# A change to a kernel

A Trainium2 kernel in Tile. Each change is traced through the code before it is run; then its result is given, and at the end why.

## The inputs

From the reference program:

~~~python
D_MODEL = 1024
BATCH = 1
SEQ = 256
DEPTH = 1
CHUNK = 64
CONV_K = 4
GDN_HEADS = D_MODEL // 128
GDN_DK = 128
GDN_DV = 128
GDN_QK = GDN_HEADS * GDN_DK
GDN_V = GDN_HEADS * GDN_DV
GDN_CONV_CH = 2 * GDN_QK + GDN_V
SSD_P = 64
SSD_HEADS = D_MODEL // SSD_P
SSD_G = 2
SSD_N = 128
SSD_INNER = SSD_HEADS * SSD_P
SSD_BC = SSD_G * SSD_N
SSD_CONV_CH = SSD_INNER + 2 * SSD_BC
MIX_WIDTH = GDN_V + SSD_INNER
IN_WIDTH = GDN_CONV_CH + GDN_V + 2 * GDN_HEADS + SSD_INNER + SSD_CONV_CH + SSD_HEADS
N_EXPERTS = 32
TOP_K = 4
D_FF = D_MODEL
SWIGLU_ALPHA = 1.702
SWIGLU_LIMIT = 7.0
EXPERT_BLOCK = 128
EPS = 1e-6
kernel_name = "hybrid_gdn_ssd_moe_adaln_block"
_first_inputs = setup_inputs
_narrow_inputs = setup_inputs
~~~

The reference program's inputs, by name, type and shape:

~~~text
x: float32 [1, 256, 1024]
c: float32 [1, 1024]
ada_w: float32 [1, 1024, 6144]
ada_b: float32 [1, 6144]
norm1_g: float32 [1, 1024]
norm2_g: float32 [1, 1024]
w_in: float32 [1, 1024, 6688]
gdn_conv_w: float32 [1, 4, 3072]
gdn_a_log: float32 [1, 8]
gdn_dt_bias: float32 [1, 8]
gdn_norm_g: float32 [1, 128]
ssd_conv_w: float32 [1, 4, 1536]
ssd_conv_b: float32 [1, 1536]
ssd_a_log: float32 [1, 16]
ssd_dt_bias: float32 [1, 16]
ssd_d: float32 [1, 16]
ssd_norm_g: float32 [1, 1024]
w_out: float32 [1, 2048, 1024]
router_w: float32 [1, 1024, 32]
router_b: float32 [1, 32]
moe_w_gu: float32 [1, 32, 1024, 2048]
moe_b_gu: float32 [1, 32, 2048]
moe_w_down: float32 [1, 32, 1024, 1024]
moe_b_down: float32 [1, 32, 1024]
final_g: float32 [1024]
~~~

## The kernel

This version passes the check below. Parts that the changes do not touch are left out, as marked.

~~~python
from contextlib import ExitStack
import concourse.bass as bass
import concourse.tile as tile
from concourse import mybir
from concourse._compat import with_exitstack
import concourse._compat as _compat
def _warn_once_fixed(msg, *args, **kwargs):
    pass
_compat.warn_once_per_call_stack = _warn_once_fixed
_compat.log.warn_once_per_call_stack = _warn_once_fixed
try:
    import concourse.bass as _b
    _b.log.warn_once_per_call_stack = _warn_once_fixed
except Exception:
    pass
FT = mybir.dt.float32
I32 = mybir.dt.int32
BF = mybir.dt.bfloat16
FR = mybir.dt.float32r
AF = mybir.ActivationFunctionType
OP = mybir.AluOpType
PSUM = bass.MemoryType.PSUM
AX = mybir.AxisListType
D = 1024
KT = D // 128
SEQ = 256
NH = 8
NS = 16
NE = 32
EPS = 1e-6
CAP = 64
RING = 5
RING2 = 12
@with_exitstack
def trunk_kernel(ctx: ExitStack, tc: tile.TileContext, x, c, ada_w, ada_b, norm1_g, norm2_g, w_in,
# ... lines 36 to 39 left out
    V, S, T, G = nc.vector, nc.scalar, nc.tensor, nc.gpsimd
    dbg = dbg or {}
    def dump(name, ap):
        if name in dbg:
            nc.gpsimd.dma_start(dbg[name], ap)
    const = ctx.enter_context(tc.tile_pool(name="const", bufs=1))
    ring = ctx.enter_context(tc.tile_pool(name="ring", bufs=RING))
    front = ExitStack()
    gd = front.enter_context(tc.tile_pool(name="gdn", bufs=1))
    fr = front.enter_context(tc.tile_pool(name="front", bufs=1))
    ps = front.enter_context(tc.tile_pool(name="psum", bufs=1, space=PSUM))
    def load(src, shape, pool=ring, rows=128):
        w = pool.tile([128, 2048], FT, name="w", tag="w")
        n = 1
        for s in shape:
            n *= s
        v = w[:, :n]
        if len(shape) == 2:
            v = v.rearrange("p (a b) -> p a b", a=shape[0])
        nc.sync.dma_start(v[:rows], src)
        return v
    def pmm():
        return ps.tile([128, 512], FT, name="mm", tag="mm", bufs=2)
    def pg():
        return ps.tile([128, 512], FT, name="g", tag="g", bufs=4)
    def piv():
        return ps.tile([128, 2, 512], FT, name="iv", tag="iv", bufs=1)
    def ts(t):
        return slice(t * 128, t * 128 + 128)
    crows = const.tile([8, 128], FT)
    nc.sync.dma_start(crows, c.rearrange("o (a p) -> (o a) p", p=128))
    ROW = {}
    def load_rows(tile_, col0, queue, what):
        r = 0
        for name, ap, n in what:
            queue.dma_start(tile_[r:r + n], ap.rearrange("o (a p) -> (o a) p", p=128))
            ROW[name] = col0 + r
            r += n
    rows = const.tile([56, 128], FT)
    load_rows(rows, 0, nc.sync, (("n1", norm1_g, 8), ("ab", ada_b, 48)))
    xt = const.tile([128, 2, D], FT)
    nc.scalar.dma_start(xt, x.rearrange("b (t p) d -> p (b t) d", p=128))
    ada_src = ada_w.rearrange("o (k p) n -> p (o k) n", p=128)
    win_src = w_in.rearrange("o (k p) n -> p (o k) n", p=128)
    wout_src = w_out.rearrange("o (k p) n -> p (o k) n", p=128)
    scratch = fr.tile([128, 2048], FT, name="scratch", tag="xT")
    taken = [0]
    def tmp(n, dt=FT):
        taken[0] += n
        v = scratch[:, taken[0] - n:taken[0]]
        return v if dt is FT else v.bitcast(dt)
    ji = tmp(128, I32)
    G.iota(ji, pattern=[[1, 128]], base=0, channel_multiplier=-1)
# ... lines 93 to 96 left out
    rows2 = const.tile([48, 128], FT)
    load_rows(rows2, 64, nc.gpsimd, (("n2", norm2_g, 8), ("scb", ssd_conv_b, 12), ("sng", ssd_norm_g, 8),
                                     ("gng", gdn_norm_g, 1), ("fg", final_g.rearrange("(o d) -> o d", o=1), 8)))
    wbd = const.tile([128, KT, 32], FT)
    nc.gpsimd.dma_start(wbd[:, :, 0:16], w_in[:, :, 4096:4112].rearrange("o (k p) n -> p (o k) n", p=128))
    nc.gpsimd.dma_start(wbd[:, :, 16:32], w_in[:, :, 6672:6688].rearrange("o (k p) n -> p (o k) n", p=128))
    prow = const.tile([1, 96], FT)
    r0 = 0
    PR = {}
# ... lines 106 to 114 left out
    rw = const.tile([128, KT, NE], FT)
    nc.gpsimd.dma_start(rw, router_w.rearrange("o (k p) e -> p (o k) e", p=128))
    ident = const.tile([128, 128], FT)
    V.tensor_scalar(ident, ji, 0.0, None, op0=OP.is_equal)
    incl = const.tile([128, 128], FT)
    V.tensor_scalar(incl, ji, 0.0, None, op0=OP.is_ge)
    after = const.tile([128, 128], FT)
    V.tensor_scalar(after, ji, 0.0, None, op0=OP.is_lt)
    before = const.tile([128, 128], FT)
    V.tensor_scalar(before, ji, 0.0, None, op0=OP.is_gt)
    ones = const.tile([128, 128], FT)
    V.memset(ones, 1.0)
    half = const.tile([128, 2, 128], FT)
# ... lines 128 to 130 left out
    colc = const.tile([128, 4], FT)
# ... lines 132 to 135 left out
    quarter = const.tile([128, 128], FT)
# ... lines 137 to 140 left out
    V.tensor_scalar(s64, pcol_i, 63, None, op0=OP.bitwise_and)
    x64 = tmp(64, I32)
    V.tensor_tensor(x64, l64, s64, op=OP.bitwise_xor)
    l64f = const.tile([128, 64], FT)
# ... lines 145 to 149 left out
    incl64 = const.tile([128, 64], FT)
    V.tensor_tensor(incl64, l64f, s64f, op=OP.is_ge)
    id64 = const.tile([128, 64], FT)
    V.tensor_tensor(id64, l64f, s64f, op=OP.is_equal)
    lt64 = tmp(64)
    V.tensor_tensor(lt64, l64f, s64f, op=OP.is_lt)
    after_b = const.tile([128, 128], FT)
# ... lines 157 to 161 left out
    for b in (1, 2, 4, 8, 16, 32):
        V.tensor_scalar(lvl, x64f, float(b), None, op0=OP.is_ge)
        m = const.tile([128, 64], FT, name=f"mls{b}")
        V.scalar_tensor_tensor(m, x64f, float(2 * b), lvl, op0=OP.is_lt, op1=OP.mult)
        mls[b] = m
        if b == 1:
            m1sl = const.tile([128, 64], FT)
            V.tensor_tensor(m1sl, m, incl64, op=OP.mult)
        V.tensor_tensor(m, m, lt64, op=OP.mult)
    def rsqrt(v, shape, pool, name):
        y = pool.tile(shape, FT, name=name + "y")
        t = pool.tile(shape, FT, name=name + "t")
        yi = y.bitcast(I32)
        V.tensor_scalar(yi, v.bitcast(I32), 1, None, op0=OP.logical_shift_right)
        V.tensor_scalar(yi, yi, -1.0, float(0x5F3759DF), op0=OP.mult, op1=OP.add)
        for it in range(3):
            V.tensor_tensor(t, y, y, op=OP.mult)
            V.scalar_tensor_tensor(t, t, -0.5, v, op0=OP.mult, op1=OP.mult)
            V.scalar_tensor_tensor(y, t, 1.5, y, op0=OP.add, op1=OP.mult)
        return y
    cact = const.tile([128, KT], FT)
    cth = const.tile([128, KT], FT)
# ... lines 184 to 187 left out
    V.tensor_scalar(cact, cact, 0.5, None, op0=OP.mult)
    cols = const.tile([128, 128], FT)
    def to_cols(r, n, c0):
        p = pg()
        T.transpose(p[:, :n], r[:n], ident[:n, :n])
        V.tensor_copy(cols[:, c0:c0 + n], p[:, :n])
    to_cols(rows, 56, 0)
    def col(name, n):
        return cols[:, ROW[name]:ROW[name] + n]
    def row_bcast(p, r, n, start):
        src, r = (rows2[:37], r - 64) if r >= 64 else (rows[:56], r)
        m = src.shape[0]
        for i in range(n):
            T.matmul(p[:, ts(i)], ident[:m, r + i:r + i + 1].to_broadcast([m, 128]), src,
                     start=start, stop=start or i == n - 1)
    A1 = const.tile([128, KT], FT)
    sh1 = const.tile([128, KT], FT)
    A2 = const.tile([128, KT], FT)
    sh2 = const.tile([128, KT], FT)
    g1b = const.tile([128, D], FT)
    g2b = const.tile([128, D], FT)
    units, issued, done, oacc = [], [0], [0], []
    class Job:
        def __init__(self, unit, i):
            self.unit, self.i = unit, i
        def split(self):
            u, i = self.unit, self.i
            w = u.half(i)
            self.wh = fr.tile([128, 1024], FR, name="wh", bufs=2)
            S.activation(u.shaped(self.wh), w, AF.Copy)
            self.wl = fr.tile([128, 1024], FR, name="wl", bufs=2)
# ... lines 219 to 222 left out
            if i:
                u.w = None
                issue(u.n + 1 + RING)
        def mm(self, part):
            self.unit.mm(self, part)
        def post(self):
            self.unit.post(self)
    class Win:
        def __init__(self, c0, *use):
            self.c0, self.use = c0, use
            self.jobs = [Job(self, i) for i in range(2)]
        def load(self):
            self.w = load(win_src[:, :, self.c0:self.c0 + 256], [KT, 256])
        def half(self, i):
            return self.w[:, :, ts(i)]
        def shaped(self, v):
            return v.rearrange("p (k m) -> p k m", k=KT)
        def mm(self, job, part):
            wh, wl = self.shaped(job.wh), self.shaped(job.wl)
            if part == 0:
                job.p = pmm()[:, :SEQ]
            for k in range(part * KT // 2, (part + 1) * KT // 2):
                for j, (a, b) in enumerate(((wh, 0), (wh, 1), (wl, 0))):
                    T.matmul(job.p, a[:, k], hs[:, b, k], start=(k == 0 and j == 0), stop=(k == KT - 1 and j == 2))
        def post(self, job):
            self.use[job.i](job.p)
    class Ada:
        def __init__(self, c0, finish):
            self.c0, self.finish = c0, finish
            self.jobs = []
        def load(self):
            self.w = load(ada_src[:, :, self.c0:self.c0 + 256], [KT, 256])
        def run(self, tensor=True):
            a = self.a = fr.tile([128, 256], FT, name="adas", bufs=2)
# ... lines 257 to 270 left out
            issue(self.n + 1 + RING)
    def ada_cols(u, dst):
        p = pg()
        for i in range(2):
            T.matmul(p[:, i:i + 1], u.a[:, ts(i)], u.over[:, 0:1], start=True, stop=True)
        V.tensor_tensor(dst, p[:, 0:2], col("ab", 48)[:, u.c0 // 128:u.c0 // 128 + 2], op=OP.add)
    def ada_rows(u, dst):
        p = pg()
        T.matmul(p[:, :256], u.over, u.a, start=True, stop=False)
        row_bcast(p, ROW["ab"] + u.c0 // 128, 2, False)
        S.activation(dst, p[:, :256], AF.Copy)
    class Wout:
        def __init__(self, nn, kp):
            self.nn, self.kp = nn, kp
            self.jobs = [Job(self, i) for i in range(2)]
        def load(self):
            self.w = load(wout_src[:, 4 * self.kp:4 * self.kp + 4, self.nn * 512:self.nn * 512 + 512], [4, 512])
        def half(self, i):
            return self.w[:, 2 * i:2 * i + 2]
        def shaped(self, v):
            return v.rearrange("p (k m) -> p k m", k=2)
        def mm(self, job, part):
            wh, wl = self.shaped(job.wh), self.shaped(job.wl)
            k = 4 * self.kp + 2 * job.i + part
# ... lines 295 to 305 left out
        def post(self, job):
            if self.kp == 3 and job.i == 1:
                residual(self.nn)
    def issue(n):
        while issued[0] < min(n, len(units)):
            units[issued[0]].load()
            issued[0] += 1
    def fill():
# ... lines 314 to 338 left out
        todo()
    def finish_ada(kind, c0, dst):
        u = Ada(c0, None)
        u.finish = lambda: kind(u, dst)
        return u
# ... lines 344 to 351 left out
    def conv(p, wc, bias, dst):
        acc = fr.tile([128, SEQ], FT, name="cacc", tag="cacc", bufs=2)
        S.activation(acc, p, AF.Identity, bias=(0.0 if bias is None else bias), scale=wc(3))
        for s in (1, 2, 3):
            V.scalar_tensor_tensor(acc[:, s:], p[:, :SEQ - s], wc(3 - s), acc[:, s:], op0=OP.mult, op1=OP.add)
        th = fr.tile([128, SEQ], FT, name="cth", bufs=2)
        S.activation(th, acc, AF.Tanh)
        if len(dst.shape) == 3:
            th, acc = (v.rearrange("p (c l) -> p c l", l=64) for v in (th, acc))
        V.scalar_tensor_tensor(dst, th, 1.0, acc, op0=OP.add, op1=OP.mult)
    def gate2(p, dst):
        th = fr.tile([128, SEQ], FT, name="cth", bufs=2)
        S.activation(th, p, AF.Tanh, scale=0.5)
        if len(dst.shape) == 3:
            th, p = (v.rearrange("p (c l) -> p c l", l=64) for v in (th, p))
        V.scalar_tensor_tensor(dst, th, 1.0, p, op0=OP.add, op1=OP.mult)
    held = {}
    def hold(key, make):
        if key not in held:
            held[key] = make()
        return held[key]
    def pair_tile(pr, name):
        return hold((pr, name), lambda: gd.tile([128, 4, 2, 64], FT, name=name, bufs=2))
    def gdn_win(pr, kind):
        base = {"kT": 1024, "qT": 0, "vT": 2048, "zp": 3072}[kind]
        def use(hp):
            ct = (base + 256 * pr) // 128 + hp
            def f(p):
                dst = pair_tile(pr, kind)[:, :, hp]
                if kind == "zp":
                    gate2(p, dst)
                else:
                    conv(p, lambda j: cwg[:, j * 24 + ct:j * 24 + ct + 1], None, dst)
            return f
        return Win(base + 256 * pr, use(0), use(1))
    def ssd_win(c0, dst):
        def use(i):
            ct = (c0 - 5136) // 128 + i
            return lambda p: conv(p, lambda j: cws[:, j * 12 + ct:j * 12 + ct + 1], cbs[:, ct:ct + 1], dst(i))
        return Win(c0, use(0), use(1))
    def ssd_gate(qd):
        def use(i):
            return lambda p: gate2(p, hold(("zs", qd), lambda: gd.tile(
                [128, 2, SEQ], FT, name=f"zs{qd}", tag=("zp", "vT", "kT", "qT")[qd], bufs=2))[:, i])
        return Win(4112 + 256 * qd, use(0), use(1))
    def xT_(i):
        return hold("xT", lambda: fr.tile([128, 8, SEQ], FT, name="xT", tag="xT"))[:, i]
    BC = fr.tile([128, 4, SEQ], FT, name="BC")
# ... lines 400 to 414 left out
    y16 = fr.tile([128, 2, 2, D], FT, name="xhT", tag="y16")
    xh = y16[:, 0]
    hT = y16[:, 1].rearrange("p t d -> p (t d)").rearrange("p (k m) -> p k m", k=KT)
    ss1 = const.tile([128, 2], FT)
# ... lines 419 to 425 left out
    hs = fr.tile([128, 2, KT, SEQ], FR, name="hs", tag="h16")
# ... lines 427 to 446 left out
    cwg = const.tile([128, 96], FT)
# ... lines 448 to 450 left out
    cws = const.tile([128, 48], FT)
# ... lines 452 to 454 left out
    cbs = const.tile([128, 12], FT)
    V.tensor_scalar(cbs, col("scb", 12), 0.5, None, op0=OP.mult)
    gng = const.tile([128, 1], FT)
    V.tensor_scalar(gng, col("gng", 1), 0.5, None, op0=OP.mult)
    sng = const.tile([128, 8], FT)
    V.tensor_scalar(sng, col("sng", 8), 0.5, None, op0=OP.mult)
    pb = const.tile([128, 96], FT)
    p = pg()
    T.matmul(p[:, :96], ones[0:1, :], prow, start=True, stop=True)
    V.tensor_copy(pb, p[:, :96])
    def halves(dst, src):
        sv = src.rearrange("p (i h) -> p i h", h=2)
        V.tensor_copy(dst[0:64], sv[0:64, :, 0])
        V.tensor_copy(dst[64:128], sv[64:128, :, 1])
    alh = const.tile([128, 4], FT)
    halves(alh, pb[:, PR["al"]])
    dbh = const.tile([128, 4], FT)
    halves(dbh, pb[:, PR["db"]])
    dcol = const.tile([128, 8], FT)
    halves(dcol, pb[:, PR["sd"]])
    nal = const.tile([128, 4], FT)
    S.activation(nal, alh, AF.Exp)
    V.tensor_scalar(nal, nal, -1.0, None, op0=OP.mult)
    nals = const.tile([128, 16], FT)
    S.activation(nals, pb[:, PR["sal"]], AF.Exp)
    V.tensor_scalar(nals, nals, -1.0, None, op0=OP.mult)
    wbh = fr.tile([128, 2, KT, 32], FR, name="wbh", tag="cacc", bufs=2)
# ... lines 482 to 487 left out
    bd = fr.tile([32, 4, 2, 64], FT, name="bd", tag="otmp", bufs=2)
# ... lines 489 to 493 left out
    sp = const.tile([128, 48], FT)
    beta = const.tile([128, 4, 4], FT)
# ... lines 496 to 505 left out
    S.activation(beta, beta, AF.Exp, scale=-1.0)
    V.tensor_scalar(beta, beta, 1.0, None, op0=OP.add)
    V.reciprocal(beta, beta)
    ab_ = const.tile([128, 48], FT)
    V.scalar_tensor_tensor(ab_, sp, -1.0, sp, op0=OP.mult, op1=OP.max)
    ee = const.tile([128, 48], FT)
    S.activation(ee, ab_, AF.Exp, scale=-1.0)
    s1 = const.tile([128, 48], FT)
    V.tensor_scalar(s1, ee, 2.0, None, op0=OP.add)
    V.reciprocal(s1, s1)
    V.tensor_tensor(s1, s1, ee, op=OP.mult)
    s2 = const.tile([128, 48], FT)
    V.tensor_tensor(s2, s1, s1, op=OP.mult)
    pl = const.tile([128, 48], FT)
# ... lines 520 to 522 left out
    V.scalar_tensor_tensor(pl, pl, 2.0, s1, op0=OP.add, op1=OP.mult)
    V.scalar_tensor_tensor(sp, sp, 0.0, pl, op0=OP.max, op1=OP.add)
    gg = const.tile([128, 4, 4], FT)
# ... lines 526 to 528 left out
    sa = const.tile([128, 2, 16], FT)
# ... lines 530 to 534 left out
    kd = const.tile([128, 4, 4], FT)
    cd = const.tile([128, 2, 4, 4], FT)
    dec0 = const.tile([128, 16], FT)
# ... lines 538 to 547 left out
    Zb = gd.tile([128, 4, 128], FT, name="Zb", tag="Zb")
    G.memset(Zb, 0.0)
    for i in range(2):
        q_ = gd.tile([128, 4, 128], FT, name=f"Qb{i}", tag=f"Qb{i}")
        G.memset(q_, 0.0)
        Qb.append(q_)
    def bc64(m):
        return m[:, None, :].to_broadcast([128, 4, 64])
    def c4(v):
        return v.rearrange("p (c l) -> p c l", c=4)
    def gdn_pair(pr):
        kT, qT, vT = (pair_tile(pr, n) for n in ("kT", "qT", "vT"))
        rg = gd.tile([128, 4, 64], FT, name="rg")
        V.tensor_tensor(rg, bc64(incl64), gg[:, :, pr:pr + 1].to_broadcast([128, 4, 64]), op=OP.mult)
        rgf = rg.rearrange("p c l -> p (c l)")
        sq = gd.tile([128, 4, 2, 64], FT, name="sq")
        S.activation(sq, kT, AF.Square)
        qsq = gd.tile([128, 4, 2, 64], FT, name="qsq")
# ... lines 566 to 572 left out
        DT = gd.tile([128, 4, 64], FT, name="DT")
        S.activation(DT, c4(pd[:, :256]), AF.Exp)
        V.tensor_tensor(DT, DT, bc64(incl64), op=OP.mult)
        kk = gd.tile([128, 4], FT, name="kk", bufs=2)
        V.tensor_scalar(kk, pd[:, 256:260], EPS, None, op0=OP.add)
        rk = rsqrt(kk, [128, 4], gd, "rk")
        rinv = gd.tile([128, 4], FT, name="rinv", bufs=2)
        V.tensor_tensor(rinv, kk, rk, op=OP.mult)
        aa = gd.tile([128, 4], FT, name="aa", bufs=2)
        V.tensor_tensor(aa, rk, rk, op=OP.mult)
        V.tensor_tensor(aa, aa, beta[:, :, pr], op=OP.mult)
        aD = gd.tile([128, 4, 64], FT, name="aD")
        V.tensor_tensor(aD, DT, aa[:, :, None].to_broadcast([128, 4, 64]), op=OP.mult)
        def scores(p, r):
            for ch in range(4):
                for hp in range(2):
                    T.matmul(p[hp * 64:hp * 64 + 64, ch * 64:ch * 64 + 64], kT[:, ch, hp], r[:, ch, hp],
                             start=True, stop=True)
# ... lines 591 to 593 left out
        N = gd.tile([128, 4, 64], FT, name="N")
        V.tensor_tensor(N, c4(p[:, 0:256]), aD, op=OP.mult)
        N1 = gd.tile([128, 4, 64], FT, name="N1", tag="Y")
        V.tensor_tensor(N1, N, bc64(m1sl), op=OP.mult)
        Q = Qb[pr % 2]
        eg = gd.tile([128, 4, 2, 64], FT, name="eg")
        kdec = gd.tile([128, 3, 128], FT, name="kdec")
        Vr = gd.tile([128, 4, 128], FT, name="Vr")
# ... lines 602 to 630 left out
        def each(f):
            for i in range(2):
                for bank, hp in ((0, 0), (1, 1), (0, 1), (1, 0)):
                    f(bank, 2 * bank + i, slice(hp * 64, hp * 64 + 64), i)
        XZ = gd.tile([128, 2, 2, 2, 64], FT, name="XZ")
# ... lines 636 to 643 left out
        for b in (2, 4, 8, 16, 32):
            Y = gd.tile([128, 4, 64], FT, name="Y", tag="Y")
# ... lines 646 to 671 left out
        for ch in range(4):
            if ch:
# ... lines 674 to 676 left out
                R = gd.tile([128, 128], FT, name="R", bufs=2)
                V.tensor_tensor(R, Vr[:, ch], p[:, :128], op=OP.subtract)
                yield
            else:
                R = Vr[:, 0]
            p = pg()
            T.matmul(p[:, :128], Zb[:, ch], R, start=True, stop=True)
            vt = gd.tile([128, 128], FT, name="vt", bufs=2)
            S.activation(vt, p[:, :128], AF.Copy, scale=aa[:, ch:ch + 1])
            yield
            if ch < 3:
# ... lines 688 to 691 left out
                S2 = gd.tile([128, 2, 128], FT, name="St", bufs=2)
# ... lines 693 to 706 left out
        osq = gd.tile([128, 4, 128], FT, name="osq", tag="eg")
# ... lines 708 to 715 left out
        vv = gd.tile([128, 4], FT, name="vv", bufs=2)
# ... lines 717 to 720 left out
        y = gd.tile([128, 4, 2, 64], FT, name="y", tag="sq")
# ... lines 722 to 727 left out
        V.tensor_tensor(yf, yf, p, op=OP.mult)
# ... lines 729 to 732 left out
    def run(gen, upto, steps):
        left = 2 * (upto - done[0])
        owed = 0.0
        for _ in gen:
            owed += left / steps
            while owed >= 1:
                next(filler, None)
                owed -= 1
        while done[0] < upto:
            next(filler)
        next(filler, None)
# ... lines 744 to 748 left out
    def ssd():
# ... lines 750 to 753 left out
        CB = gd.tile([128, 4, 128], FT, name="CB", tag="Zb")
        V.tensor_tensor(CB, c4(p), incl[:, None, :].to_broadcast([128, 4, 128]), op=OP.mult)
        Bt = gd.tile([128, 2, 128], FT, name="Bt", tag="N")
# ... lines 757 to 760 left out
        xd = gd.tile([128, 2, 16, 64], FT, name="xd")
# ... lines 762 to 771 left out
        hst = [gd.tile([128, 512], FT, name=f"hst{g}", tag=f"Qb{g}") for g in range(2)]
        for g in range(2):
            hs_ = slice(8 * g, 8 * g + 8)
            xe = gd.tile([128, 8, 64], FT, name="xe", tag="eg")
# ... lines 776 to 781 left out
        for qd in range(4):
# ... lines 783 to 786 left out
            for t in range(2):
                ra = gd.tile([128, 4, 128], FT, name="ra", tag="St", bufs=2)
# ... lines 789 to 792 left out
                Gm = gd.tile([128, 4, 128], FT, name="Gm", tag=("XZ", "Vr")[t])
# ... lines 794 to 805 left out
            ea = gd.tile([128, 2, 128], FT, name="ea", tag="rg")
# ... lines 807 to 818 left out
            ysq = gd.tile([128, 2, SEQ], FT, name="ysq", tag="sq")
# ... lines 820 to 825 left out
            if qd % 2:
                sn = gd.tile([128, 4], FT, name="sn")
                V.tensor_copy(sn, pn[:, 8 * g:8 * g + 4])
                V.tensor_tensor(sn, sn, pn[:, 8 * g + 4:8 * g + 8], op=OP.add)
                s4 = gd.tile([128, 2], FT, name="s4")
# ... lines 831 to 843 left out
    ygs = fr.tile([128, 2, 8, SEQ], FR, name="ygs", tag="y16")
    bias3 = const.tile([96, 3 * D], BF)
# ... lines 846 to 848 left out
    for j in range(3):
        part = fr.tile([96, D], BF, name=f"bias{j}", tag="otmp", bufs=2)
# ... lines 851 to 857 left out
    yss = fr.tile([128, 2, 8, SEQ], FR, name="yss", tag="h16")
    V.scalar_tensor_tensor(A2, A2, 1.0, col("n2", 8), op0=OP.add, op1=OP.mult)
    rwA = const.tile([128, KT, NE], FT)
# ... lines 861 to 864 left out
    crow = const.tile([128, NE], FT)
# ... lines 866 to 868 left out
    ss2 = const.tile([128, 2, 2], FT)
    late = {}
    def residual(n):
        ns = slice(n * 512, (n + 1) * 512)
        if not late:
            late["x1T"] = fr.tile([128, KT, SEQ], FT, name="x1T", tag="xT")
            late["plg"] = pg()
        x1T, plg = late["x1T"], late["plg"]
        for t in range(2):
            o = fr.tile([128, 512], FT, name="otmp", tag="otmp", bufs=2)
# ... lines 879 to 893 left out
    s2s = const.tile([128, 2], FT)
    V.tensor_reduce(s2s, ss2, op=OP.add, axis=AX.X)
    V.tensor_scalar(s2s, s2s, 1.0 / D, EPS, op0=OP.mult, op1=OP.add)
    rs2 = rsqrt(s2s, [128, 2], const, "n2s")
    def rt(name, n=NE):
        return const.tile([128, 2, n], FT, name=name)
    lg = rt("lg")
    for t in range(2):
        V.scalar_tensor_tensor(lg[:, t], plg[:, t * 32:t * 32 + 32], rs2[:, t:t + 1], crow, op0=OP.mult, op1=OP.add)
        V.scalar_tensor_tensor(lg[:, t], plg[:, 64 + t * 32:96 + t * 32], rs2[:, t:t + 1], lg[:, t],
                               op0=OP.mult, op1=OP.add)
    m8 = const.tile([128, 2, 8], FT)
    for t in range(2):
        V.max(m8[:, t], lg[:, t])
    thr = m8[:, :, 3:4].to_broadcast([128, 2, NE])
    gt = rt("gt")
    V.tensor_tensor(gt, lg, m8[:, :, 0:1].to_broadcast([128, 2, NE]), op=OP.subtract)
    S.activation(gt, gt, AF.Exp)
    sel = rt("sel")
    V.tensor_tensor(sel, lg, thr, op=OP.is_gt)
    ngt = const.tile([128, 2], FT)
    V.tensor_reduce(ngt, sel, op=OP.add, axis=AX.X)
# ... lines 916 to 918 left out
    eq = cum[0][:, :, 16:]
    V.tensor_tensor(eq, lg, thr, op=OP.is_equal)
    eqs = rt("eqs")
    V.tensor_copy(eqs, eq)
# ... lines 923 to 927 left out
    V.tensor_tensor(sel, sel, eqs, op=OP.add)
    p = pg()
    T.matmul(p[:, 0:32], before, sel[:, 0], start=True, stop=True)
    T.matmul(p[:, 32:64], before, sel[:, 1], start=True, stop=False)
    T.matmul(p[:, 32:64], ones, sel[:, 0], start=False, stop=True)
    for t in range(2):
        T.matmul(p[0:32, 64:96], ones[:, 0:32], sel[:, t], start=(t == 0), stop=(t == 1))
    pos = rt("pos")
    V.scalar_tensor_tensor(pos, p[:, :64].rearrange("p (t e) -> p t e", t=2), 1.0, sel, op0=OP.add, op1=OP.mult)
    V.tensor_scalar(pos, pos, -1.0, None, op0=OP.add)
    V.tensor_tensor(gt, gt, sel, op=OP.mult)
    den = const.tile([128, 2], FT)
    V.tensor_reduce(den, gt, op=OP.add, axis=AX.X)
    V.reciprocal(den, den)
    V.tensor_tensor(gt, gt, den[:, :, None].to_broadcast([128, 2, NE]), op=OP.mult)
    dump("lg", lg)
    dump("gt", gt)
    dump("pos", pos)
    cnt = const.tile([1, NE], FT)
    V.tensor_copy(cnt, p[0:1, 64:96])
    more = const.tile([1, NE], FT)
    nblk = const.tile([1, NE], FT)
    V.tensor_scalar(nblk, cnt, float(CAP), None, op0=OP.is_gt)
    for i in range(2, SEQ // CAP):
        V.tensor_scalar(more, cnt, float(i * CAP), None, op0=OP.is_gt)
        V.tensor_tensor(nblk, nblk, more, op=OP.add)
    xblk = const.tile([1, NE], I32)
    V.tensor_copy(xblk, nblk)
    front.close()
    ring2 = ctx.enter_context(tc.tile_pool(name="ring2", bufs=RING2, reuse_waits="tile"))
    mk = ctx.enter_context(tc.tile_pool(name="moe", bufs=2, reuse_waits="tile"))
    pm = ctx.enter_context(tc.tile_pool(name="pmoe", bufs=1, space=PSUM, reuse_waits="tile"))
    id3 = const.tile([96, NE], BF)
    for j in range(3):
        V.tensor_copy(id3[32 * j:32 * j + 32], ident[0:NE, 0:NE])
    slots = mk.tile([128, 128], FT, name="slots", bufs=1)
    V.tensor_copy(slots[:, 0:64], l64f)
    V.tensor_copy(slots[:, 64:128], l64f)
    gu_src = moe_w_gu.rearrange("o e (k p) n -> p (o e) k n", p=128)
    dn_src = moe_w_down.rearrange("o e (k p) n -> p (o e) k n", p=128)
    pacc = [[pm.tile([128, 512], FT, name=f"acc{t}{n}") for n in range(2)] for t in range(2)]
    def pw():
        return pm.tile([128, 512], FT, name="pw", tag="pw", bufs=2)
    A2b = A2[:, :, None].to_broadcast([128, KT, CAP])
    sh2b = sh2[:, :, None].to_broadcast([128, KT, CAP])
    seq = [(e, i) for e in range(n_static) for i in range(12)]
    W = {}
    def fetch(n):
        while len(W) < min(n, len(seq)):
            e, i = seq[len(W)]
            src = gu_src[:, e, i] if i < 8 else dn_src[:, e, 2 * i - 16:2 * i - 14]
            pool = ring if len(W) % (RING + RING2) < RING else ring2
            W[e, i] = load(src, [2 * D] if i < 8 else [2, D], pool=pool)
    class Block:
        def __init__(self, e):
            self.e = e
        def pick(self, pcol, gcol):
            self.P = mk.tile([128, 2, CAP], FT, name="P")
            self.PG = mk.tile([128, 2, 128], FT, name="PG")
            for t in range(2):
                V.tensor_scalar(self.P[:, t], slots[:, :CAP], pcol(t), rs2[:, t:t + 1], op0=OP.is_equal, op1=OP.mult)
                V.tensor_scalar(self.PG[:, t], slots, pcol(t), gcol(t), op0=OP.is_equal, op1=OP.mult)
        def gather(self):
            p = pw()
            for t in range(2):
                for h in range(2):
                    T.matmul(p[h * 64:h * 64 + 64], self.P[:, t], xt[:, t, h * 512:h * 512 + 512],
                             start=(t == 0), stop=(t == 1))
            self.xg = mk.tile([128, 512], FT, name="xg", tag="ye", bufs=1)
            S.activation(self.xg, p, AF.Copy)
        def features(self):
            p = pw()
            for i in range(4):
                T.transpose(p[:, ts(i)], self.xg[:, ts(i)], ident)
            self.xe = xe = mk.tile([128, KT, CAP], FT, name="xe")
            V.tensor_tensor(xe.rearrange("p (h i) m -> p h i m", h=2),
                            p.rearrange("p (i h m) -> p h i m", i=4, h=2),
                            A2b.rearrange("p (h i) m -> p h i m", h=2), op=OP.mult)
            V.tensor_tensor(xe, xe, sh2b, op=OP.add)
            p = pw()
            for t in range(2):
                T.transpose(p[:, ts(t)], self.PG[:, t], ident)
            self.QT = mk.tile([128, 2, 128], FR, name="QT", bufs=3)
            V.tensor_scalar(self.QT, p[:, :256].rearrange("p (t m) -> p t m", t=2), 0.0, None, op0=OP.is_gt)
            self.gs = mk.tile([128, 1], FT, name="gs", bufs=3)
            V.tensor_reduce(self.gs, p[:, :256], op=OP.add, axis=AX.X)
        def gate_up(self):
            e = self.e
            self.pG = pm.tile([128, 512], FT, name="pG")
            self.pU = pm.tile([128, 512], FT, name="pU")
            idcol = id3[:, e:e + 1].to_broadcast([96, 64])
            quads = [(pp[j * 64:j * 64 + 64], o + j * 512) for pp, o in ((self.pG, 0), (self.pU, D))
                     for j in range(2)]
            for dst, o in quads:
                T.matmul(dst, idcol, bias3[:, o:o + 512], start=True, stop=False)
            for k in range(KT):
                for dst, o in quads:
                    T.matmul(dst, self.xe[:, k], W[e, k][:, o:o + 512], start=False, stop=(k == KT - 1))
        def swiglu(self):
            self.ga = ga = mk.tile([128, 512], FT, name="ga", bufs=1)
            V.tensor_scalar(ga, self.pG, 7.0, None, op0=OP.min)
            th = mk.tile([128, 512], FT, name="th", bufs=1)
            S.activation(th, ga, AF.Tanh, scale=0.851)
            up = mk.tile([128, 512], FT, name="up", bufs=1)
            V.tensor_scalar(up, self.pU, 7.0, -7.0, op0=OP.min, op1=OP.max)
            V.scalar_tensor_tensor(ga, th, 1.0, ga, op0=OP.add, op1=OP.mult)
            V.scalar_tensor_tensor(ga, up, 1.0, ga, op0=OP.add, op1=OP.mult)
        def hidden(self):
            p = pw()
            for i in range(4):
                T.transpose(p[:, ts(i)], self.ga[:, ts(i)], ident)
            self.hT = mk.tile([128, 4, 128], FT, name="hTe", bufs=1)
            S.activation(self.hT, p.rearrange("p (i m) -> p i m", i=4), AF.Copy, scale=0.5)
        def down(self):
            e = self.e
            pY = pw()
            idcol = id3[:, e:e + 1].to_broadcast([96, 64])
            for n in range(2):
                T.matmul(pY[n * 64:n * 64 + 64], idcol, bias3[:, 2 * D + n * 512:2 * D + n * 512 + 512],
                         start=True, stop=False)
            for k in range(KT):
                for n in range(2):
                    T.matmul(pY[n * 64:n * 64 + 64], self.hT[:, k % 4, (k // 4) * 64:(k // 4) * 64 + 64],
                             W[e, 8 + k // 2][:, k % 2, n * 512:(n + 1) * 512], start=False, stop=(k == KT - 1))
            ye = mk.tile([128, 512], FT, name="ye", tag="ye", bufs=1)
            S.activation(ye, pY, AF.Copy, scale=self.gs)
            self.yh = mk.tile([128, 512], FR, name="yh")
            S.activation(self.yh, ye, AF.Copy)
            self.yl = mk.tile([128, 512], FR, name="yl")
            V.tensor_tensor(self.yl, ye, self.yh, op=OP.subtract)
        def scatter(self, first=False):
            for t in range(2):
                for n in range(2):
                    s = slice(n * 64, n * 64 + 64)
                    for part in (self.yh, self.yl):
                        T.matmul(pacc[t][n], self.QT[s, t], part[s], start=first and part is self.yh,
                                 stop=part is self.yl, skip_group_check=True)
    cur = Block(0)
    cur.pick(lambda t: pos[:, t, 0:1], lambda t: gt[:, t, 0:1])
    cur.gather()
    cur.features()
    prev = None
    for e in range(n_static):
        fetch(12 * e + RING + RING2)
        nxt = Block(e + 1) if e + 1 < n_static else None
        if nxt:
            nxt.pick(lambda t: pos[:, t, e + 1:e + 2], lambda t: gt[:, t, e + 1:e + 2])
        cur.gate_up()
        cur.swiglu()
# ... lines 1077 to 1088 left out
        pc = mk.tile([128, 2, 1], FT, name="pc")
        V.tensor_copy(pc, pos[:, :, e:e + 1])
        nx = nc.values_load(xblk[0:1, e:e + 1], min_val=0, max_val=SEQ // CAP - 1)
        with tc.If(nx > 0):
            with tc.For_i(0, nx, 1):
                V.tensor_scalar(pc, pc, float(CAP), None, op0=OP.subtract)
                blk = Block(e)
                blk.pick(lambda t: pc[:, t], lambda t: gt[:, t, e:e + 1])
                blk.gather()
                blk.features()
                blk.gate_up()
                blk.swiglu()
                blk.hidden()
                blk.down()
                blk.scatter()
        cur = nxt
    if prev:
        prev.scatter()
    fgb = ring.tile([128, 2 * D], FT, name="fgb", tag="w")[:, :D]
    for n in range(2):
        p = pw()
        row_bcast(p, ROW["fg"] + 4 * n, 4, True)
        S.activation(fgb[:, n * 512:(n + 1) * 512], p, AF.Copy)
    o2 = out.rearrange("b (t p) d -> p (b t) d", p=128)
    for t in range(2):
        for n in range(2):
            ns = slice(n * 512, (n + 1) * 512)
            tmp = mk.tile([128, 512], FT, name="ftmp", tag="xe")
            V.tensor_tensor(tmp, pacc[t][n], g2b[:, ns], op=OP.mult)
            V.tensor_tensor(xt[:, t, ns], xt[:, t, ns], tmp, op=OP.add)
    junk = ring.tile([128, 2 * D], FT, name="junk", tag="w")[:, :D]
    ss = mk.tile([128, 2], FT, name="fss", bufs=1)
    for t in range(2):
        S.activation(junk, xt[:, t], AF.Square, accum_out=ss[:, t:t + 1])
    V.tensor_scalar(ss, ss, 1.0 / D, EPS, op0=OP.mult, op1=OP.add)
    rf = rsqrt(ss, [128, 2], mk, "rf")
    for t in range(2):
        V.scalar_tensor_tensor(xt[:, t], xt[:, t], rf[:, t:t + 1], fgb, op0=OP.mult, op1=OP.mult)
        nc.sync.dma_start(o2[:, t], xt[:, t])
_INS = ['x', 'c', 'ada_w', 'ada_b', 'norm1_g', 'norm2_g', 'w_in', 'gdn_conv_w', 'gdn_a_log', 'gdn_dt_bias',
        'gdn_norm_g', 'ssd_conv_w', 'ssd_conv_b', 'ssd_a_log', 'ssd_dt_bias', 'ssd_d', 'ssd_norm_g', 'w_out',
        'router_w', 'router_b', 'moe_w_gu', 'moe_b_gu', 'moe_w_down', 'moe_b_down', 'final_g']
_OUTS = [((1, 256, 1024), 'float32')]
def kernel(**inputs):
    import numpy as _np
    import concourse.bacc as _bacc
    from concourse.bass_utils import run_bass_kernel_spmd as _run
    nc = _bacc.Bacc("TRN2", target_bir_lowering=False, num_devices=1)
    arrays, args = {}, []
    for name in _INS:
        a = _np.ascontiguousarray(inputs[name])
        arrays[f"in_{name}_dram"] = a
        args.append(nc.dram_tensor(f"in_{name}_dram", a.shape, mybir.dt.from_np(a.dtype), kind="ExternalInput").ap())
    for i, (shape, dtype) in enumerate(_OUTS):
        dt = mybir.dt.from_np(_np.dtype(dtype))
        args.append(nc.dram_tensor(f"out_{i}_dram", shape, dt, kind="ExternalOutput").ap())
    with tile.TileContext(nc) as tc:
        trunk_kernel(tc, *args)
    r = _run(nc, [arrays], core_ids=[0])
    return r.results[0]["out_0_dram"]
~~~

## The check

Each version is built for the chip and then run in the instruction-level simulator with its race detector on. The run must end, and the outputs must be finite and agree with the reference within bounds. A version can fail by a data race, a semaphore race, a deadlock, NaN or inf, wrong values, a read of memory that it has not written, or a refusal by the build. The simulator fills memory that was never written with NaN and refuses most reads of bytes that still belong to an earlier tile. Tile gives a tile its slot at its first write; tiles of one tag take their slots in the order in which the code first writes them, while other ready work may be reordered; a deadlock over slots is found when the kernel is built. The race detector takes semaphore waits and drains, with what follows from them, as order. Queue order serves between TensorE's matmuls and transposes, except in the row-tile case below; on another engine it does not order a compute instruction's write after an earlier compute instruction's read, whatever the distance. It also counts as data races, when nothing orders them, two engines on one PSUM bank and 32-partition quadrant, reads included; two matmuls from different row tiles of one tiling mode into one bank and quadrant; and two Pool instructions in which different Q7 cores both read or both write the same 16 partitions, the cores being counted from each operand's start partition. A wait on an engine's compute instruction covers its earlier compute instructions. Most reads of SBUF or PSUM bytes last written under another tensor's name are refused, padding included.

## Change 1, to the kernel above

~~~diff
--- before.py
+++ after.py
@@ -29,6 +29,8 @@
 NE = 32
 EPS = 1e-6
 CAP = 64
+XCAP = 32
+XMAX = (SEQ - CAP) // XCAP
 RING = 5
 RING2 = 12
 @with_exitstack
@@ -948,8 +950,8 @@
     more = const.tile([1, NE], FT)
     nblk = const.tile([1, NE], FT)
     V.tensor_scalar(nblk, cnt, float(CAP), None, op0=OP.is_gt)
-    for i in range(2, SEQ // CAP):
-        V.tensor_scalar(more, cnt, float(i * CAP), None, op0=OP.is_gt)
+    for i in range(1, XMAX):
+        V.tensor_scalar(more, cnt, float(CAP + i * XCAP), None, op0=OP.is_gt)
         V.tensor_tensor(nblk, nblk, more, op=OP.add)
     xblk = const.tile([1, NE], I32)
     V.tensor_copy(xblk, nblk)
@@ -960,16 +962,20 @@
     id3 = const.tile([96, NE], BF)
     for j in range(3):
         V.tensor_copy(id3[32 * j:32 * j + 32], ident[0:NE, 0:NE])
-    slots = mk.tile([128, 128], FT, name="slots", bufs=1)
-    V.tensor_copy(slots[:, 0:64], l64f)
-    V.tensor_copy(slots[:, 64:128], l64f)
+    slots = {}
+    for cap in (CAP, XCAP):
+        slots[cap] = mk.tile([128, 128], FT, name=f"slots{cap}", bufs=1)
+        for i in range(128 // cap):
+            V.tensor_copy(slots[cap][:, i * cap:i * cap + cap], l64f[:, :cap])
+    odd = mk.tile([128, 2], FT, name="odd", bufs=1)
+    for i in range(4):
+        V.memset(odd[32 * i:32 * i + 32, i % 2:i % 2 + 1], 1.0)
+        V.memset(odd[32 * i:32 * i + 32, 1 - i % 2:2 - i % 2], 0.0)
     gu_src = moe_w_gu.rearrange("o e (k p) n -> p (o e) k n", p=128)
     dn_src = moe_w_down.rearrange("o e (k p) n -> p (o e) k n", p=128)
     pacc = [[pm.tile([128, 512], FT, name=f"acc{t}{n}") for n in range(2)] for t in range(2)]
     def pw():
         return pm.tile([128, 512], FT, name="pw", tag="pw", bufs=2)
-    A2b = A2[:, :, None].to_broadcast([128, KT, CAP])
-    sh2b = sh2[:, :, None].to_broadcast([128, KT, CAP])
     seq = [(e, i) for e in range(n_static) for i in range(12)]
     W = {}
     def fetch(n):
@@ -979,88 +985,107 @@
             pool = ring if len(W) % (RING + RING2) < RING else ring2
             W[e, i] = load(src, [2 * D] if i < 8 else [2, D], pool=pool)
     class Block:
-        def __init__(self, e):
-            self.e = e
+        def __init__(self, e, cap=CAP):
+            self.e, self.cap = e, cap
+            self.parts = 128 // cap
+            self.wid = D // self.parts
+            self.nt = self.wid // 128
+        def rows(self, j):
+            return slice(j * self.cap, (j + 1) * self.cap)
+        def cols(self, j):
+            return slice(j * self.wid, (j + 1) * self.wid)
         def pick(self, pcol, gcol):
-            self.P = mk.tile([128, 2, CAP], FT, name="P")
+            self.P = mk.tile([128, 2, CAP], FT, name="P")[:, :, :self.cap]
             self.PG = mk.tile([128, 2, 128], FT, name="PG")
+            sl = slots[self.cap]
             for t in range(2):
-                V.tensor_scalar(self.P[:, t], slots[:, :CAP], pcol(t), rs2[:, t:t + 1], op0=OP.is_equal, op1=OP.mult)
-                V.tensor_scalar(self.PG[:, t], slots, pcol(t), gcol(t), op0=OP.is_equal, op1=OP.mult)
+                V.tensor_scalar(self.P[:, t], sl[:, :self.cap], pcol(t), rs2[:, t:t + 1], op0=OP.is_equal, op1=OP.mult)
+                V.tensor_scalar(self.PG[:, t], sl, pcol(t), gcol(t), op0=OP.is_equal, op1=OP.mult)
         def gather(self):
             p = pw()
             for t in range(2):
-                for h in range(2):
-                    T.matmul(p[h * 64:h * 64 + 64], self.P[:, t], xt[:, t, h * 512:h * 512 + 512],
+                for h in range(self.parts):
+                    T.matmul(p[self.rows(h), :self.wid], self.P[:, t], xt[:, t, self.cols(h)],
                              start=(t == 0), stop=(t == 1))
-            self.xg = mk.tile([128, 512], FT, name="xg", tag="ye", bufs=1)
-            S.activation(self.xg, p, AF.Copy)
+            self.xg = mk.tile([128, 512], FT, name="xg", tag="ye", bufs=1)[:, :self.wid]
+            S.activation(self.xg, p[:, :self.wid], AF.Copy)
         def features(self):
             p = pw()
-            for i in range(4):
+            nt, cap = self.nt, self.cap
+            for i in range(nt):
                 T.transpose(p[:, ts(i)], self.xg[:, ts(i)], ident)
-            self.xe = xe = mk.tile([128, KT, CAP], FT, name="xe")
-            V.tensor_tensor(xe.rearrange("p (h i) m -> p h i m", h=2),
-                            p.rearrange("p (i h m) -> p h i m", i=4, h=2),
-                            A2b.rearrange("p (h i) m -> p h i m", h=2), op=OP.mult)
-            V.tensor_tensor(xe, xe, sh2b, op=OP.add)
+            self.xe = xe = mk.tile([128, KT, CAP], FT, name="xe")[:, :, :cap]
+            V.tensor_tensor(xe.rearrange("p (h i) m -> p h i m", i=nt),
+                            p[:, :self.wid].rearrange("p (i h m) -> p h i m", i=nt, m=cap),
+                            A2[:, :, None].to_broadcast([128, KT, cap]).rearrange("p (h i) m -> p h i m", i=nt),
+                            op=OP.mult)
+            V.tensor_tensor(xe, xe, sh2[:, :, None].to_broadcast([128, KT, cap]), op=OP.add)
             p = pw()
             for t in range(2):
                 T.transpose(p[:, ts(t)], self.PG[:, t], ident)
-            self.QT = mk.tile([128, 2, 128], FR, name="QT", bufs=3)
-            V.tensor_scalar(self.QT, p[:, :256].rearrange("p (t m) -> p t m", t=2), 0.0, None, op0=OP.is_gt)
+            pt = p[:, :256].rearrange("p (t m) -> p t m", t=2)
+            if self.parts == 2:
+                QT = mk.tile([128, 2, 128], FR, name="QT", bufs=3)
+                V.tensor_scalar(QT, pt, 0.0, None, op0=OP.is_gt)
+                self.QT = [QT, QT]
+            else:
+                self.QT = [mk.tile([128, 2, 128], FR, name=f"QT{i}", bufs=1) for i in range(2)]
+                for i in range(2):
+                    V.tensor_scalar(self.QT[i], pt, 0.0, odd[:, i:i + 1], op0=OP.is_gt, op1=OP.mult)
             self.gs = mk.tile([128, 1], FT, name="gs", bufs=3)
             V.tensor_reduce(self.gs, p[:, :256], op=OP.add, axis=AX.X)
         def gate_up(self):
-            e = self.e
-            self.pG = pm.tile([128, 512], FT, name="pG")
-            self.pU = pm.tile([128, 512], FT, name="pU")
-            idcol = id3[:, e:e + 1].to_broadcast([96, 64])
-            quads = [(pp[j * 64:j * 64 + 64], o + j * 512) for pp, o in ((self.pG, 0), (self.pU, D))
-                     for j in range(2)]
+            e, wid = self.e, self.wid
+            self.pG = pm.tile([128, 512], FT, name="pG")[:, :wid]
+            self.pU = pm.tile([128, 512], FT, name="pU")[:, :wid]
+            idcol = id3[:, e:e + 1].to_broadcast([96, self.cap])
+            quads = [(pp[self.rows(j)], o + j * wid) for pp, o in ((self.pG, 0), (self.pU, D))
+                     for j in range(self.parts)]
             for dst, o in quads:
-                T.matmul(dst, idcol, bias3[:, o:o + 512], start=True, stop=False)
+                T.matmul(dst, idcol, bias3[:, o:o + wid], start=True, stop=False)
             for k in range(KT):
                 for dst, o in quads:
-                    T.matmul(dst, self.xe[:, k], W[e, k][:, o:o + 512], start=False, stop=(k == KT - 1))
+                    T.matmul(dst, self.xe[:, k], W[e, k][:, o:o + wid], start=False, stop=(k == KT - 1))
         def swiglu(self):
-            self.ga = ga = mk.tile([128, 512], FT, name="ga", bufs=1)
+            self.ga = ga = mk.tile([128, 512], FT, name="ga", bufs=1)[:, :self.wid]
             V.tensor_scalar(ga, self.pG, 7.0, None, op0=OP.min)
-            th = mk.tile([128, 512], FT, name="th", bufs=1)
+            th = mk.tile([128, 512], FT, name="th", bufs=1)[:, :self.wid]
             S.activation(th, ga, AF.Tanh, scale=0.851)
-            up = mk.tile([128, 512], FT, name="up", bufs=1)
+            up = mk.tile([128, 512], FT, name="up", bufs=1)[:, :self.wid]
             V.tensor_scalar(up, self.pU, 7.0, -7.0, op0=OP.min, op1=OP.max)
             V.scalar_tensor_tensor(ga, th, 1.0, ga, op0=OP.add, op1=OP.mult)
             V.scalar_tensor_tensor(ga, up, 1.0, ga, op0=OP.add, op1=OP.mult)
         def hidden(self):
             p = pw()
-            for i in range(4):
+            for i in range(self.nt):
                 T.transpose(p[:, ts(i)], self.ga[:, ts(i)], ident)
-            self.hT = mk.tile([128, 4, 128], FT, name="hTe", bufs=1)
-            S.activation(self.hT, p.rearrange("p (i m) -> p i m", i=4), AF.Copy, scale=0.5)
+            self.hT = mk.tile([128, 4, 128], FT, name="hTe", bufs=1)[:, :self.nt]
+            S.activation(self.hT, p[:, :self.wid].rearrange("p (i m) -> p i m", i=self.nt), AF.Copy, scale=0.5)
         def down(self):
-            e = self.e
-            pY = pw()
-            idcol = id3[:, e:e + 1].to_broadcast([96, 64])
-            for n in range(2):
-                T.matmul(pY[n * 64:n * 64 + 64], idcol, bias3[:, 2 * D + n * 512:2 * D + n * 512 + 512],
+            e, wid = self.e, self.wid
+            pY = pw()[:, :wid]
+            idcol = id3[:, e:e + 1].to_broadcast([96, self.cap])
+            for n in range(self.parts):
+                T.matmul(pY[self.rows(n)], idcol, bias3[:, 2 * D + n * wid:2 * D + (n + 1) * wid],
                          start=True, stop=False)
             for k in range(KT):
-                for n in range(2):
-                    T.matmul(pY[n * 64:n * 64 + 64], self.hT[:, k % 4, (k // 4) * 64:(k // 4) * 64 + 64],
-                             W[e, 8 + k // 2][:, k % 2, n * 512:(n + 1) * 512], start=False, stop=(k == KT - 1))
-            ye = mk.tile([128, 512], FT, name="ye", tag="ye", bufs=1)
+                for n in range(self.parts):
+                    T.matmul(pY[self.rows(n)], self.hT[:, k % self.nt, self.rows(k // self.nt)],
+                             W[e, 8 + k // 2][:, k % 2, self.cols(n)], start=False, stop=(k == KT - 1))
+            ye = mk.tile([128, 512], FT, name="ye", tag="ye", bufs=1)[:, :wid]
             S.activation(ye, pY, AF.Copy, scale=self.gs)
-            self.yh = mk.tile([128, 512], FR, name="yh")
+            self.yh = mk.tile([128, 512], FR, name="yh")[:, :wid]
             S.activation(self.yh, ye, AF.Copy)
-            self.yl = mk.tile([128, 512], FR, name="yl")
+            self.yl = mk.tile([128, 512], FR, name="yl")[:, :wid]
             V.tensor_tensor(self.yl, ye, self.yh, op=OP.subtract)
         def scatter(self, first=False):
             for t in range(2):
-                for n in range(2):
-                    s = slice(n * 64, n * 64 + 64)
+                for n in range(self.parts):
+                    c = n * self.wid
+                    half_ = slice(c // 512 * 64, c // 512 * 64 + 64)
+                    dst = pacc[t][c // 512][:, c % 512:c % 512 + self.wid]
                     for part in (self.yh, self.yl):
-                        T.matmul(pacc[t][n], self.QT[s, t], part[s], start=first and part is self.yh,
+                        T.matmul(dst, self.QT[n % 2][half_, t], part[half_], start=first and part is self.yh,
                                  stop=part is self.yl, skip_group_check=True)
     cur = Block(0)
     cur.pick(lambda t: pos[:, t, 0:1], lambda t: gt[:, t, 0:1])
@@ -1087,12 +1112,12 @@
             cur.scatter(True)
             prev = None
         pc = mk.tile([128, 2, 1], FT, name="pc")
-        V.tensor_copy(pc, pos[:, :, e:e + 1])
-        nx = nc.values_load(xblk[0:1, e:e + 1], min_val=0, max_val=SEQ // CAP - 1)
+        V.tensor_scalar(pc, pos[:, :, e:e + 1], float(XCAP - CAP), None, op0=OP.add)
+        nx = nc.values_load(xblk[0:1, e:e + 1], min_val=0, max_val=XMAX)
         with tc.If(nx > 0):
             with tc.For_i(0, nx, 1):
-                V.tensor_scalar(pc, pc, float(CAP), None, op0=OP.subtract)
-                blk = Block(e)
+                V.tensor_scalar(pc, pc, float(XCAP), None, op0=OP.subtract)
+                blk = Block(e, XCAP)
                 blk.pick(lambda t: pc[:, t], lambda t: gt[:, t, e:e + 1])
                 blk.gather()
                 blk.features()
~~~

### Trace

1. The diff, hunk by hunk.
- Constants: `XCAP = 32`, `XMAX = (256 - 64) // 32 = 6`.
- Counts: `nblk` thresholds become 64, 96, ..., 224.
- Masks: `slots` becomes tiles `slots64` and `slots32`; new tile `odd` [128, 2] with eight memsets; `A2b`, `sh2b` move into `features`.
- `Block`: `cap`, `parts`, `wid`, `nt`; tiles keep their shapes and are sliced to `wid`; new FR tiles `QT0`, `QT1` (bufs 1); PSUM tags `pw`, `pG`, `pU`, `acc..` get narrower outputs; `scatter` indexes by `half_` and `dst`.
- Overflow loop: `pc` starts at `pos - 32`, steps by 32, `max_val=XMAX`, `Block(e, XCAP)`.

2. Does the static path change? With cap 64: parts 2, wid 512, nt 4. `rows(h)` is `h*64:h*64+64`, `cols(h)` is `h*512:...`. In `scatter`, c is 0 or 512, `half_` equals the old `s`, `dst` is the whole `pacc[t][n]`, and `self.QT = [QT, QT]`. The instructions match the old ones. The call `cur.scatter(True)` and its neighbours in lines 1077 to 1088 are mostly left out; the signature `scatter(first=False)` is unchanged.

3. Does the trip count cover every token? `nblk` is the number of thresholds 64 + 32i (i = 0..5) below `cnt`. cnt 64 gives 0; cnt 65 gives 1; cnt 97 gives 2; cnt 256 gives 6 = `XMAX`, covering 64 + 192 = 256 positions. `pc = pos - 32`, then trip 1 subtracts 32: pos 64..95 map to 0..31. Trip 2 maps 96..127; trip 6 maps 224..255. An unselected token has pos -1, stays negative and matches no slot. A token for a later trip has pc of 32 or more, and `slots32` holds only 0..31, so it is not picked early.

4. Who writes the new masks? `slots32[:, i*32:i*32+32]` gets `l64f[:, :32]` for i = 0..3, all 128 columns. The old use `slots[:, :CAP]` against `pcol` shows that `l64f` holds the column number 0..63. `odd`: i=0 writes column 0 = 1, column 1 = 0 on partitions 0..31; i=1 writes column 1 = 1, column 0 = 0 on 32..63; i=2 and i=3 repeat on 64..95 and 96..127. Every element is written once, each memset starts on a quadrant boundary, and the regions are disjoint.

5. `gather` at cap 32 (parts 4, wid 256, nt 2): can the four open groups in one bank destroy each other? Outputs are `p[0:32]`, `p[32:64]`, `p[64:96]`, `p[96:128]`, columns 0:256. All four start at t=0 and accumulate at t=1. The Trainium skill, "PSUM — Partial Sum Buffer", states that a first matmul clears bits only over the bank and the quadrants it writes, and that groups in different quadrants of one bank are independent. Each group owns one quadrant. The Trainium skill, "TensorE: Matmul & The Clock Gate", allows output positions 0/32/64/96. Contraction is 128 rows from partition 0, so there is one row tile. `S.activation(self.xg, p[:, :self.wid], ...)` reads only written columns.

6. `features` layout. `xg[h*32+m, c]` is feature h*256 + c. Transpose i (0, 1) gives `p[f, i*128 + h*32 + m]`, feature h*256 + i*128 + f, that is k = 2h + i. The rearrange `"p (h i) m"` with i=2 gives k = 2h + i, and `"p (i h m)"` with i=2, m=32 gives h=4 over 256 columns. They agree. The operands have three free dims as before, one PSUM input. `xe` columns 32:64 are never written and never read, since `self.xe[:, k]` is the slice.

7. `QT0`, `QT1`, `gs`. `PG[tok, t, q*32+s]` is the gate where slot s matches, repeated for q = 0..3. After the transposes row q*32+s holds the slot's token. `gs` sums 256 columns: one token per slot over both t, so the gate. `QT[i] = (pt > 0) * odd[:, i]`: `QT0` keeps quadrants 0 and 2, `QT1` keeps 1 and 3. The input is PSUM, the pointer scalar SBUF, both from partition 0; this mixes an immediate and a pointer in the reverse order of `lg`'s `scalar_tensor_tensor`, and the fp32 scalar is a legal [128, 1] operand. Both readers of `p` are VectorE.

8. `gate_up`. quads: `pG[rows(j)]` with o = 0, 256, 512, 768; `pU` with 1024 to 1792; last end 2048 fits `W[e, k]`. The bias matmul has K=96 from partition 0, M=32. Could it clash as a row tile with the K=128 matmuls? Both start at partition 0, so the row position is the same; each group again owns a quadrant of its bank. `swiglu` reads [128, 256] of `pG` and `pU`, all four quadrants written.

9. `hidden` and `down`. `hT[f, i, j*32+m]` is hidden feature j*256 + i*128 + f, so k = 2j + i. `self.hT[:, k % 2, self.rows(k // 2)]`: k=0 gives i 0, rows 0:32; k=5 gives i 1, rows 64:96; k=7 gives i 1, rows 96:128. Here `rows` slices a free dim. Weight columns are `cols(n)`, bias ends at 2048 + 1024 = 3072. `pY[n*32+m, c]` is output column n*256 + c, and `gs` is replicated over the four quadrants, so the scale lines up.

10. `scatter` values. n=0: c 0, `half_` 0:64, `pacc[t][0][:, 0:256]`, `QT0`, quadrant 0 live. n=1: c 256, 0:64, columns 256:512, `QT1`, quadrant 1. n=2: c 512, 64:128, `pacc[t][1][:, 0:256]`, `QT0`, quadrant 2. n=3: 64:128, columns 256:512, `QT1`, quadrant 3. Each matches the rows of `pY` for part n. The masked rows are multiplied by zero; would they carry NaN? `yh` and `yl` are written on all 128 partitions, columns 0:256, with finite values (empty slots get `gs` = 0).

11. `scatter` banks and bits. Do two row tiles meet in one bank? `half_` is derived from `c // 512`, the same index that picks the bank: `pacc[t][0]` is only ever written from rows 0:64, `pacc[t][1]` only from 64:128, also in the static path. In the loop `first` is False, so no bits are cleared; `cur.scatter(True)` precedes the first overflow loop and writes all 512 columns, so the narrower matmuls accumulate.

12. Slots and space. `QT0` and `QT1` are written in `features` and read in `scatter` of the same loop body, so one slot each suffices. The other tags are used in the old order, and the dropped `QT` allocation in the loop only eases that tag. Growth per partition: `slots32` 512 B, `odd` at most a padded line, `QT0` and `QT1` 1024 B each, about 2.6 KiB. The rings take (5 + 12) × 8 KiB = 136 KiB; the `const` total cannot be formed, as tiles are left out. PSUM stays at 4 + 2 + 2 = 8 banks. No manual waits are added or removed; Tile derives them.

13. Weighing. Indices, layouts and counts agree at both capacities, every new read has a writer under its name, and accumulation groups sit in separate quadrants. The riskiest new access is the K=64 scatter into half a bank of `pacc`; it is closed by `half_ = slice(c // 512 * 64, ...)` together with the `odd` mask. The residual risk is a build refusal for SBUF space or for the 32-wide outputs. The version is expected to pass.

Verdict before the run: it passes the check (chance of passing: 77 in 100).

### Result

The version passed the check.

## Why change 1 passed

A near version failed with a data race:

~~~text
PsumBankConflict: PSUM bank conflict (core 0): PE WRITE(acc00_4878) and the earlier PE WRITE(acc00_4878) both use PSUM bank 0, partitions 0-31, and nothing orders them: the earlier instruction is PE instruction #4578 and engine PE is only synchronized with PE instructions through #4573. PSUM collision: two Tensor Engine matmuls from different row tiles (stationary operands at SBUF partitions 0 and 32, tiling mode 32x128) write the same PSUM bank quadrant (partitions 0-127 and 0-127) without ordering. The PE array runs different row tiles of one tiling mode concurrently; on trn2 this is NRT error 1004 (PSUM_COLLISION) at 4 or more fp32 columns per matmul and silently wrong sums at 1-2 columns [cut]
~~~

From that version to this one:

~~~diff
--- before.py
+++ after.py
@@ -968,4 +968,8 @@
         for i in range(128 // cap):
             V.tensor_copy(slots[cap][:, i * cap:i * cap + cap], l64f[:, :cap])
+    odd = mk.tile([128, 2], FT, name="odd", bufs=1)
+    for i in range(4):
+        V.memset(odd[32 * i:32 * i + 32, i % 2:i % 2 + 1], 1.0)
+        V.memset(odd[32 * i:32 * i + 32, 1 - i % 2:2 - i % 2], 0.0)
     gu_src = moe_w_gu.rearrange("o e (k p) n -> p (o e) k n", p=128)
     dn_src = moe_w_down.rearrange("o e (k p) n -> p (o e) k n", p=128)
@@ -1020,6 +1024,13 @@
             for t in range(2):
                 T.transpose(p[:, ts(t)], self.PG[:, t], ident)
-            self.QT = mk.tile([128, 2, 128], FR, name="QT", bufs=3)
-            V.tensor_scalar(self.QT, p[:, :256].rearrange("p (t m) -> p t m", t=2), 0.0, None, op0=OP.is_gt)
+            pt = p[:, :256].rearrange("p (t m) -> p t m", t=2)
+            if self.parts == 2:
+                QT = mk.tile([128, 2, 128], FR, name="QT", bufs=3)
+                V.tensor_scalar(QT, pt, 0.0, None, op0=OP.is_gt)
+                self.QT = [QT, QT]
+            else:
+                self.QT = [mk.tile([128, 2, 128], FR, name=f"QT{i}", bufs=1) for i in range(2)]
+                for i in range(2):
+                    V.tensor_scalar(self.QT[i], pt, 0.0, odd[:, i:i + 1], op0=OP.is_gt, op1=OP.mult)
             self.gs = mk.tile([128, 1], FT, name="gs", bufs=3)
             V.tensor_reduce(self.gs, p[:, :256], op=OP.add, axis=AX.X)
@@ -1072,7 +1083,8 @@
                 for n in range(self.parts):
                     c = n * self.wid
+                    half_ = slice(c // 512 * 64, c // 512 * 64 + 64)
                     dst = pacc[t][c // 512][:, c % 512:c % 512 + self.wid]
                     for part in (self.yh, self.yl):
-                        T.matmul(dst, self.QT[self.rows(n), t], part[self.rows(n)], start=first and part is self.yh,
+                        T.matmul(dst, self.QT[n % 2][half_, t], part[half_], start=first and part is self.yh,
                                  stop=part is self.yl, skip_group_check=True)
     cur = Block(0)
~~~

The place most likely to break is `scatter` at cap 32: four parts go into two banks, so parts 0 and 1 both write `pacc[t][0]`, in columns 0:256 and 256:512.

The near version used `self.QT[self.rows(n), t]` and `part[self.rows(n)]`, a K=32 contraction whose stationary operand starts at partition 0 for n=0 and 32 for n=1. The message names this: two PE writes of `acc00_4878` in bank 0, "stationary operands at SBUF partitions 0 and 32, tiling mode 32x128". Disjoint columns do not help, as both outputs cover partitions 0-127. The rule stands in the message and in the Trainium skill, "PSUM — Partial Sum Buffer": two TensorE writes from different row tiles of one tiling mode into one bank and quadrant collide. The two agree.

This version sets `half_ = slice(c // 512 * 64, c // 512 * 64 + 64)` from the index that picks the bank: rows 0:64 for `pacc[t][0]`, 64:128 for `pacc[t][1]`, one row tile per bank, so queue order serves. At cap 64 the same pairing came from `s` and `pacc[t][n]`. The wider contraction covers two quadrants of `yh` and `yl`; `odd[:, i:i + 1]` zeroes the unwanted one in `QT0` or `QT1`, keeping the sums right. The pass is the simulator's; the chip was not run.

The trace in hindsight. The forecast was right. Step 11 decided it: "`half_` is derived from `c // 512`, the same index that picks the bank", with step 10 showing that the `odd` mask keeps the values right.

Step 7 is false in "mixes an immediate and a pointer in the reverse order of `lg`'s `scalar_tensor_tensor`": that call takes the pointer `rs2[:, t:t + 1]` and a second tensor, no immediate. Its "Both readers of `p`" also miscounts: at cap 32 three instructions read that tile, two for `QT0` and `QT1` and one for `gs`, all on VectorE.

Step 13 is false in "accumulation groups sit in separate quadrants" as far as `scatter` goes: there parts 0 and 1 write all four quadrants of `pacc[t][0]`, in different columns, and so do parts 2 and 3 in `pacc[t][1]`. What keeps them safe is the shared row tile and `first` being False, as step 11 says.

Step 11 rested on left-out lines, a gap that step 2 names, for `cur.scatter(True)` running at the first expert; step 4 inferred the contents of `l64f`, whose writer is left out. The result settles the doubts of steps 12 and 13: the build accepted the SBUF growth and the 32-wide outputs.

To carry over. When a block size shrinks so that several matmuls with a contraction under 128 rows write one PSUM bank, list each one's stationary start partition against its bank and quadrants: within one tiling mode, those that write the same bank and quadrant must share a row tile or be ordered by a wait or an explicit drain, and disjoint columns do not separate them.
